# A change to a kernel

A Trainium2 kernel in raw Bass. Each change is traced through the code before it is run; then its result is given, and at the end why.

## The inputs

From the reference program:

~~~python
D_MODEL = 1024
BATCH = 1
SEQ = 512
DEPTH = 1
MLSTM_HEADS = 4
MLSTM_WIDTH = D_MODEL
MLSTM_VDIM = MLSTM_WIDTH // MLSTM_HEADS
MLSTM_QKDIM = MLSTM_VDIM // 2
MLSTM_CONV = 4
MLSTM_CHUNK = 64
S5_WIDTH = D_MODEL // 2
S5_GROUP = 16
S5_GROUPS = S5_WIDTH // S5_GROUP
S5_STATE = 64
S5_DT_MIN = 1e-3
S5_DT_MAX = 1e-1
FFN_HIDDEN = ((8 * D_MODEL // 3 + 127) // 128) * 128
FFN_CONV = 3
ALPHA = (2.0 * DEPTH) ** 0.25
BETA = (8.0 * DEPTH) ** -0.25
LN_EPS = 1e-5
IN_SIZES = (MLSTM_WIDTH, MLSTM_WIDTH, MLSTM_HEADS, MLSTM_HEADS, S5_WIDTH, D_MODEL, D_MODEL)
IN_WIDTH = sum(IN_SIZES)
IN_SPLITS = tuple(int(s) for s in np.cumsum(IN_SIZES)[:-1])
F_OFF = 2 * MLSTM_WIDTH + MLSTM_HEADS
_first_inputs = first_inputs
_narrow_inputs = first_inputs
D_MIX = D_MODEL
ATT_HEADS = 8
HEAD_DIM = 64
D_ATT = ATT_HEADS * HEAD_DIM
D_CONV = D_MIX - D_ATT
DILATED_PATTERNS = ((128, 1), (512, 4), (2048, 16))
ROPE_THETA = 500000.0
ROT_DIM = HEAD_DIM // 4
CONV_WIDTH = 31
def setup_inputs(seed=0):
    out = dict(first_inputs(seed))
    for name, value in second_inputs(seed + 1).items():
        if name != "x":
            out[name + "_2"] = value
    return out
def setup_inputs(seed=0):
    import zlib
    import numpy as np
    out = dict(_drawn_inputs(seed))
    spreads = {}
    factors = {'mem_2': 4.172,
     'norm_mix_g_2': 8.0,
     'conv_b_2': 8.0,
     'conv_ln_g_2': 8.0,
     'conv_ln_b_2': 8.0,
     'norm_x_g_2': 8.0,
     'norm_mem_g_2': 8.0,
     'w_xq_2': 4.916,
     'w_xk_2': 4.942,
     'w_xv_2': 3.941,
     'w_xo_2': 3.923,
     'norm_mlp_g_2': 37.452,
     'norm_final_g_2': 7.784}
    for name, (base, spread) in spreads.items():
        noise = np.random.default_rng([zlib.crc32(name.encode()), seed]).standard_normal(out[name].shape)
        drawn = base * np.exp(spread * noise) if base else spread * noise
        out[name] = __import__('jax').numpy.asarray(drawn.astype(out[name].dtype))
    for name, factor in factors.items():
        out[name] = (out[name] * factor).astype(out[name].dtype)
    return out
~~~

## The kernel

This version passes the check below. Parts that the changes do not touch are left out, as marked.

~~~python
import concourse.bass as bass
from concourse import mybir
from contextlib import ExitStack
import math
import numpy as np
F32 = mybir.dt.float32
F32R = mybir.dt.float32r
ALU = mybir.AluOpType
ACT = mybir.ActivationFunctionType
AX = mybir.AxisListType
P = 128
S = 512
TT = S // P
D = 1024
KD = D // P
H1 = 4
VD = D // H1
# ... lines 18 to 23 left out
US = S5W // P
NG = S5W // S5G
LC = 8
NC = S // LC
FFH = ((8 * D // 3 + 127) // 128) * 128
FT = FFH // P
# ... lines 30 to 39 left out
DA = H2 * HD2
AT = DA // P
CW = 31
HALO = (CW - 1) // 2
NMEM = 256
MT = NMEM // P
# ... lines 46 to 52 left out
NEG = -1e30
# ... lines 54 to 62 left out
COL_AT, NCOL = {}, 0
# ... lines 64 to 68 left out
        self.sem, self.by, self.n = sem, by, 0
        self.open = order is None
        keys = () if order is None else range(order) if isinstance(order, int) else order
        self.at = {key: by * (i + 1) for i, key in enumerate(keys)}
    def up(self, key=0):
        self.n += self.by
        if self.open:
            self.at[key] = self.n
        assert self.at[key] == self.n, key
        return self.sem, self.by
# ... lines 79 to 85 left out
        self.whole, self.name = whole, name
    def up(self, key=0):
        return self.whole.up((self.name, key))
# ... lines 89 to 92 left out
        return self.whole.sem, max(v for (name, _), v in self.whole.at.items() if name == self.name)
class Waits:
    def __init__(self, engine, done):
        self.engine, self.done, self.n, self.seen = engine, done, 0, {}
    def wait_ge(self, sem, value):
        if self.seen.get(id(sem), 0) < value:
            self.seen[id(sem)] = value
            self.engine.wait_ge(sem, value)
    def step(self):
        self.n += 1
        return self.done, 1
    def settle(self):
        if self.n:
            self.wait_ge(self.done, self.n)
        return self.engine
def part_4(buf, a, b, c):
    return buf[:, 0:a * b * c].rearrange("p (a b c) -> p a b c", a=a, b=b)
def part(buf, at, *shape):
    n = 1
    for s_ in shape:
        n *= s_
    v = buf[:, at:at + n]
    if len(shape) == 2:
        return v.rearrange("p (a b) -> p a b", a=shape[0])
    if len(shape) == 3:
        return v.rearrange("p (a b c) -> p a b c", a=shape[0], b=shape[1])
    return v
def build(nc, io, out):
    with ExitStack() as ctx:
        def sem(name):
# ... lines 123 to 131 stand in the diff
        bank = [ctx.enter_context(nc.psum_tensor(f"bank{i}", [P, 512], F32)) for i in range(8)]
        ctx.enter_context(nc.Block())
        BASE, END = 16512, 229344
        assert nc.sbuf_base <= BASE
        def place(name, at, shape, dt=F32):
# ... lines 137 to 141 left out
        NRAW, NSPL, BW, NSCR = 3, 3, 1024, 3
        x_tok = place("x_tok", 0, [TT, D])
        h_hi = place("h_hi", 4096, [KD, S], F32R)
        h_lo = place("h_lo", 8192, [KD, S], F32R)
# ... lines 146 to 150 left out
        ones = place("ones", 22072, [P])
        causal = place("causal", 22200, [P])
        scr = place("scr", 22328, [NSCR, 512])
        half = place("half", 23864, [4, KD])
        mod = place("mod", 23896, [4 * KD])
        stats = place("stats", 23928, [16, 6])
        mv = place("mv", 24024, [16, 2])
        sm = place("sm", 24056, [8, 16])
        aeT = place("aeT", 24184, [TT, 36])
        grow = place("grow", 24328, [D])[:, :]
        X = 25352
        xmT = place("xmT", X, [KD, S])
        xcT = place("xcT", X + 4096, [KD, S])
        usys = place("usys", X + 8192, [KD * S])
        s5a = place("s5a", X + 12288, [15568])
# ... lines 166 to 168 left out
        xn1 = part(s5a, 4096, TT, D)
# ... lines 170 to 184 left out
        pads = [part(grow, 512 * i, 512).rearrange("p (j g c) -> p j g c", g=2, c=S5G) for i in range(2)]
        iota = aeT[:, :, :].rearrange("p a b -> p (a b)")[:, 0:NC]
        us_d, ys_d, k_d = (nc.dram_tensor(f"{n}_rows", (S5W, w), F32, kind="Internal").ap() for n, w in (("us", S), ("ys", S), ("k", LC * S5G)))
        usT = part(usys, 0, US, S)
        U5 = part(usys, KD * S // 2, NG, NC)
        ysT = part(usys, KD * S // 2, US, S)
# ... lines 191 to 198 stand in the diff
        v_tok = place("v_tok", X + 20480, [TT, H1, VD + 2])
        rows = place("rows", X + 24608, [6, S])
        rows8, sel = rows[:, 2, :], rows[:, 4, :]
        q_all, k_all = part(usys, 0, H1, S), part(usys, H1 * S, H1, S)
# ... lines 203 to 210 left out
        xn2 = flat_branch.rearrange("p (t d) -> p t d", t=TT)
# ... lines 212 to 216 left out
        mn_hi = place("mn_hi", X + 23760, [KD, NMEM], F32R)
        mn_lo = place("mn_lo", X + 21712, [KD, NMEM], F32R)
        mem_tok = part(flat_branch, 0, MT, D)
# ... lines 220 to 234 left out
        band = part(aa, 12800, TT, S)
# ... lines 236 to 252 left out
        def col(name, i=0, n=1, p0=0, p1=P):
            at = COL_AT[name] + i
            return cols[p0:p1, at:at + n]
        c_act = sm[:, 7, 0:KD]
# ... lines 257 to 286 left out
        MIX_HEAD, MIX_TAIL = [(c, g) for c in range(2) for g in (0, 2)], [(c, g) for c in range(2) for g in (4, 6)]
# ... lines 288 to 315 left out
        ORDER = list(BLOCKS)
        INDEX = {key: i for i, key in enumerate(ORDER)}
        SLOT = {("mix", 1, 4): 3, ("mix", 1, 6): 4, ("fd1", 1, FH - 1): 5, ("fd1", 1, 8): 6}
        BEFORE, AHEAD, held, turn_ = {}, [], {}, 0
        for key in ORDER:
# ... lines 321 to 336 left out
        for n, (p_, kk) in enumerate(ADA_ORDER):
            ADA_STEPS.setdefault(first_ga + ADA_FROM + n // 2, []).append((p_, kk))
        for kk in range(KD):
# ... lines 340 to 355 left out
        for r_, (key, parts) in enumerate(STREAM):
            seen[r_ % NRAW] += 16 * len(parts)
            RAW_AT[key], RAW_SLOT[key] = (raw_loaded[r_ % NRAW], seen[r_ % NRAW]), r_ % NRAW
        def views(buf, slot, parts):
            at, res = 0, []
# ... lines 361 to 366 left out
        def slot_views(bufs, key):
            at, res = 0, []
            for _, a, b in BLOCKS[key]:
                res.append(bufs[SLOT[key]][:, at:at + a * b].rearrange("p (a b) -> p a b", a=a))
                at += a * b
            return res
        TAGS = ["x", "hd0", "hd1", "hd2", "hd3", "mem", "m0", "m0n", "m1", "m1n", "f0", "f0n", "f1", "f1n", "cv", "w0", "w1", "c0", "c1", "z0", "z1"]
        HI = [(h, i) for h in range(H1) for i in range(TT)]
# ... lines 375 to 382 stand in the diff
        ys_rows_out, ys_in = signal("ys_rows_out", LC, 16), signal("ys_in", 1, 16)
# ... lines 384 to 396 stand in the diff
        turned = signal("turned")
        ada_col = signal("ada_col_done")
# ... lines 399 to 410 left out
        hi_set = signal("w_hi_set", ORDER)
# ... lines 412 to 415 left out
        c_set = signal("c_set", 1)
# ... lines 417 to 424 left out
        s5_mul = signal("s5_mul", [(hf, n) for hf in range(2) for n in range(4)])
        x5_set = signal("s5_states_set", [(hf, i) for hf in range(2) for i in range(2)])
# ... lines 427 to 433 stand in the diff
        mod_set = signal("mod_set", [0, 1, 3, 4])
# ... lines 435 to 441 stand in the diff
        fd_r, ud_r = (fd0_r, fd1_r), (ud0_r, ud1_r)
        us_out = signal("us_out", US)
# ... lines 444 to 467 left out
        mem_norm = signal("mem_normed", MT)
        xk_out = signal("xk_out", KD)
        gp_zero = signal("gp_zero", 1)
        fg_out, f_cv, f_gelu, fv_mul = (signal(n, FT) for n in ("fg_out", "f_conv", "f_gelu", "fv_mul"))
# ... lines 472 to 490 left out
        bank_at, freed, sums_free, taps_free = {}, [None] * 8, {}, []
        turn = {"acc": 0, "misc": 0}
        XV_BANKS = [(0, 4), (1, 5)]
        ring = {"acc": [0, 1, 2, 3], "misc": [4, 5, 6, 7]}
        def take(which, key, free):
            turn[which] = (turn[which] + 1) % len(ring[which])
            b = bank_at[key] = ring[which][turn[which]]
            if freed[b]:
                pe.wait_ge(*freed[b])
            freed[b] = free
            return bank[b]
        def at(hi, lo, i, t=None):
            s_ = slice(0, hi.shape[2]) if t is None else slice(t * P, (t + 1) * P)
            return hi[:, i, s_], lo[:, i, s_]
        def block(key):
            pe.wait_ge(*lo_made[key])
            return list(zip(slot_views(W_HI, key), slot_views(W_LO, key)))
        def product(key, ps, wv, kt, hi, lo, ready):
            for i in range(kt):
                rh, rl = at(hi, lo, i)
                pe.wait_ge(*ready[i])
                te.matmul(ps, wv[0][:, i, :], rh, start=(i == 0), stop=False)
                te.matmul(ps, wv[0][:, i, :], rl, start=False, stop=False)
                last = te.matmul(ps, wv[1][:, i, :], rh, start=False, stop=(i == kt - 1))
            last.then_inc(*gemm.up(key))
        def feature(key, hi, lo, ready, free, n=S):
# ... lines 517 to 522 stand in the diff
            gn = min(2, kt - g)
            for i in range(gn):
                pe.wait_ge(*ready[g + i])
            for t, b in enumerate(banks):
                if g == 0 and freed[b]:
                    pe.wait_ge(*freed[b])
                for i in range(gn):
# ... lines 530 to 533 left out
                    last = te.matmul(bank[b][:, :], al, wv[0][:, i, :], start=False, stop=final)
# ... lines 535 to 541 left out
        def tail(stage, kt, chains, hi, lo, ready, free):
            for t in range(TT):
                for c, chain in enumerate(chains):
                    b = 4 * c + t
                    for n, (g, key, part_) in enumerate(chain):
                        wv = block(key)[part_]
                        for i in range(min(2, kt - g)):
# ... lines 549 to 552 left out
                            last = te.matmul(bank[b][:, :], al, wv[0][:, i, :], start=False, stop=n == len(chain) - 1 and g + i + 1 >= min(kt, g + 2))
                    last.then_inc(*tile_done.up((stage, c, t)))
                    freed[b] = free(c, t)
        def block_over(key):
            if gemm.at.get(key) is not None:
                return gemm[key]
            stage, c, _ = key
            return tile_done[stage, c, max(t for s_, c_, t in tile_done.at if s_ == stage and c_ == c)]
        def transpose(key, srcs, free, which="misc"):
            ps = take(which, key, free)
# ... lines 563 to 568 stand in the diff
            for f in range(KD):
                last = te.matmul(ps[:, f:f + 1], grow[:, f * P:(f + 1) * P], ones[:, 0:1], start=True, stop=True)
            last.then_inc(*ada_col.up(part_))
        def row_sums(part_):
            pe.wait_ge(*ada_sum[part_])
            for j in range(2):
                ps = take("misc", ("ada", part_, j), g_set[part_, j])
                te.matmul(ps[:, :], ones[:, :], grow[:, j * 512:(j + 1) * 512], start=True, stop=True).then_inc(*ada_row.up((part_, j)))
# ... lines 577 to 592 stand in the diff
                pe.wait_ge(*g5_set.all)
                pe.wait_ge(*pad_set.all)
                for j in range(NST):
                    J, q = divmod(j, 4)
                    o = ps[32 * q:32 * q + 32, J * P:(J + 1) * P]
                    for i in range(2):
                        last = te.matmul(o, pads[i][:, j, :, :].rearrange("p g c -> p (g c)"), G5[i][:, j, 0:LC, :].rearrange("p d c -> p (d c)"), start=(i == 0), stop=(i == 1), tile_position=(0, 32 * q))
                last.then_inc(*s5_k.up())
# ... lines 601 to 604 left out
            def s5_inputs():
                pe.wait_ge(*us_chunks_in.all)
                pe.wait_ge(*mt_out.all)
                for hf in range(2):
                    for i in range(2):
                        ps = take("misc", ("w5", hf, i), s5_mul[hf, 2 * i + 1])
                        for a in range(8):
                            j = 8 * hf + a
                            for g in range(2):
                                gs = slice(64 * g, 64 * g + 64)
                                last = te.matmul(ps[gs, a * NC:(a + 1) * NC], BT5[i][:, j, gs], U5[:, 2 * j + g, :], start=True, stop=True, tile_position=(0, 64 * g))
# ... lines 616 to 696 left out
            for h in range(H1):
# ... lines 698 to 706 left out
                W = WS[h % 2]
                for i in range(TT):
                    ps = take("misc", ("hv", h, i), hm_out[h, i])
                    pe.wait_ge(*s_mul[h, i])
                    for j in range(i + 1):
                        last = te.matmul(ps[:, 0:VD + 2], W[:, j, i * P:(i + 1) * P], v_tok[:, j, h, :], start=(j == 0), stop=(j == i))
# ... lines 713 to 720 left out
            for n, (kind, m) in enumerate(ORDER[first_ga:first_ga + 2 * KD]):
# ... lines 722 to 726 left out
                else:
                    feature(("ya", m), g_hi, g_lo, [g_ls[i] for i in range(KD)], ya_mul[m])
                if n == ADA_FROM + 5:
# ... lines 730 to 744 stand in the diff
                feature(("xk", m), mn_hi, mn_lo, [mn_ls[i] for i in range(KD)], xk_out[m], NMEM)
            ring["acc"], turn["acc"] = [0, 1, 2, 3], 3
# ... lines 747 to 761 stand in the diff
                    for c in range(2):
                        for g in range(0, FH, 2):
                            token(("fd0", c, g), FH, act_hi, act_lo, [act_ls[i] for i in range(FH)], lambda c, t: fd0_r[c, t])
            a_ready = [act_ls[FH + i] for i in range(FH)]
            freed[6:8] = [ada_sum[5]] * 2
# ... lines 767 to 787 left out
            def att_scores(h):
                for i in range(TT):
                    ps = take("misc", ("as", h, i), at_max[h, i])
# ... lines 791 to 882 left out
        def ps_of(key):
            return bank[bank_at[key]]
        made = {"hi": 0, "pool": 0}
# ... lines 886 to 907 left out
        def act_norm(tag, xs, outs, at_, row, rms, names):
            act.wait_ge(*scale_set[tag])
            for t, (x, o) in enumerate(zip(xs, outs)):
                shift = 0.0 if rms else sm[:, row + 2, at_ + t:at_ + t + 1]
                sc.activation(o, x, ACT.Identity, bias=shift, scale=sm[:, row + 1, at_ + t:at_ + t + 1]).then_inc(*xn_set.up(names[t]))
        def act_load_rows(dst, src, signal_):
            sc.dma_start(dst, src.partition_broadcast(P)).then_inc(*signal_)
        def turn_biased(stage, f, hi, scale, bias, func, sv_sig, hi_sig, lo_sig, n=S):
            sv = scr[:, f % NSCR, 0:n]
            act.wait_ge(*turned[stage, f])
            if f >= NSCR:
                act.wait_ge(*lo_sig[f - NSCR])
# ... lines 920 to 925 stand in the diff
        def scalar():
            act.wait_ge(*const_in.all)
            sc.activation(c_act, col("c", 0, KD), ACT.Silu).then_inc(*c_set.up())
            sc.activation(s5v[:, 0, :], col("log_dt", 0, NST), ACT.Exp).then_inc(*s5_act.up("dt"))
# ... lines 930 to 932 left out
            sc.activation(pw5[:, 0:288], pw5[:, 288:576], ACT.Sin, scale=SIN_SCALE).then_inc(*s5_act.up("cs"))
            act_root("x", TT, 0, 0)
            act_norm("x", [x_tok[:, t, :] for t in range(TT)], [xn1[:, t, :] for t in range(TT)], 0, 0, False, ["x0", "x1", "x2", "x3"])
# ... lines 936 to 942 stand in the diff
                sc.activation(usT[:, m, :].rearrange("p (t k) -> p k t", t=LC), ps_of(("us", m))[:, :].rearrange("p (k t) -> p k t", t=LC), ACT.Identity, bias=col("b_us", m)).then_inc(*us_out.up(m))
                act.wait_ge(*us_out[m])
                sc.dma_start(us_d[m * P:(m + 1) * P, :], usT[:, m, :]).then_inc(*us_rows_out.up(m))
            def s5_kernel():
                act.wait_ge(*s5_k[0])
                act.wait_ge(*h1_lo.all)
                sc.activation(K5, ps_of("k5")[:, :], ACT.Copy).then_inc(*k5_out.up())
# ... lines 950 to 1061 left out
            def decays(h):
                W = WS[h % 2]
# ... lines 1064 to 1092 left out
            for kind, m in ORDER[first_ga:first_ga + 2 * KD]:
                high_ahead(kind, m)
                sv = scr[:, m % NSCR, :]
                if kind == "ga":
# ... lines 1097 to 1107 left out
                    if m == 2:
                        act.wait_ge(*turned["hm", KD - 1])
                        for i, src in enumerate((io["b_ada"][0, 2 * D:3 * D], io["ln1_gain"][0], io["ln1_bias"][0])):
                            act_load_rows(part(rows_m, D * i, D), src, rows1_in.up(i))
                else:
                    act.wait_ge(*y_mix[m])
                    sc.activation(y_hi[:, m, :], sv, ACT.Copy, scale=0.5).then_inc(*y_hs.up(m))
                    if m == 3:
# ... lines 1116 to 1128 stand in the diff
            norm_pair("m0", xn2, 0, ["m0", "m1"], False)
            for m in range(KD):
                act.wait_ge(*gemm["xk", m])
                sc.activation(xkT[:, m, :], ps_of(("xk", m))[:, 0:NMEM], ACT.Copy).then_inc(*xk_out.up(m))
                high_to(INDEX["xk", m] + 3)
                if m == 2:
                    act_root("m1", 2, 2, 0)
                if m == 6:
                    norm_pair("m1", xn2, 2, ["m2", "m3"], False)
# ... lines 1138 to 1144 stand in the diff
            for k_ in range(2):
                for m in range(k_ * FH, (k_ + 1) * FH):
                    i, f = m % 2, m - k_ * FH
                    high_ahead("fg", m)
                    act.wait_ge(*gemm["fg", m])
                    if m >= 2:
                        act.wait_ge(*f_cv[m - 2])
                    sc.activation(gp[i][:, 2:S + 2], ps_of(("fg", m))[:, :], ACT.Copy).then_inc(*fg_out.up(m))
# ... lines 1153 to 1240 left out
            norm_tiles("w0", xn4, 0, ["w0", "w1"])
            norm_tiles("w1", xn4, 2, ["w2", "w3"])
# ... lines 1243 to 1275 left out
            norm_tiles("c0", xn5, 0, ["c0", "c1"])
            norm_tiles("c1", xn5, 2, ["c2", "c3"])
# ... lines 1278 to 1298 left out
        def low_part(hi_sig, f, lo, src, scale, hi, lo_sig):
            dve.wait_ge(*hi_sig[f])
            ve.scalar_tensor_tensor(lo, src, scale, hi.bitcast(F32), ALU.mult, ALU.subtract).then_inc(*lo_sig.up(f))
# ... lines 1302 to 1319 left out
        def inverse(tag, v, y, t_, done=None):
# ... lines 1321 to 1351 left out
        def add_tile(stage, c, t, taken, last=True):
# ... lines 1353 to 1358 left out
        def add_gated(stage, c, t, scale, taken=None):
            s_ = slice(c * 512, (c + 1) * 512)
            x, z = x_tok[:, t, s_], bank[t if taken else 4 * c + t][:, :]
            dve.wait_ge(*tile_done[stage, c, t])
            ve.tensor_tensor(z, z, grow[:, s_], ALU.mult).then_inc(*dve.step())
            dve.settle()
            if taken:
                ve.scalar_tensor_tensor(x, x, scale, z, ALU.mult, ALU.add).then_inc(*taken.up((c, t)))
            else:
                ve.scalar_tensor_tensor(z, x, scale, z, ALU.mult, ALU.add).then_inc(*dve.step())
                dve.settle().bn_stats(stats[:, 2 * t + c, :], z).then_inc(*dve.step())
        def ada_add(p_, kk, wv, mark):
# ... lines 1371 to 1381 stand in the diff
                for free in sums_free[p_]:
                    dve.wait_ge(*free)
            else:
                dve.settle()
                dve.wait_ge(*ada_step[p_, kk - 1])
            for j in range(2):
                s_ = slice(j * 512, (j + 1) * 512)
                done = dve.step() if j == 0 else ada_sum.up(p_) if kk == KD - 1 else ada_step.up((p_, kk))
# ... lines 1390 to 1399 left out
        def ada_columns(p_, at_, plus1):
            dve.wait_ge(*ada_col[p_])
            ve.scalar_tensor_tensor(mod[:, at_:at_ + KD], ps_of(("ada", p_))[:, 0:KD], plus1, col("b_ada", at_, KD), ALU.add, ALU.add).then_inc(*mod_set.up(p_))
        def ada_rows(p_, rows_, rows_in):
            dve.wait_ge(*ada_row[p_, 1])
            dve.wait_ge(*rows_in.all)
            for j in range(2):
                s_ = slice(j * 512, (j + 1) * 512)
                ve.scalar_tensor_tensor(grow[:, s_], ps_of(("ada", p_, j))[:, :], 1.0, rows_[:, s_], ALU.add, ALU.add).then_inc(*g_set.up((p_, j)))
        def vector():
            V = lambda i: s5v[:, i, :]
            lre, lim = col("lam_re", 0, NST), col("lam_im", 0, NST)
            DT, TH, FR, T0, T1, DEN, ZR, ZI, T2, F8 = range(10)
            dve.wait_ge(*const_in.all)
            for i, nm in enumerate(("b_om", "b_ga", "b_gb", "mgain")):
                ve.tensor_scalar(half[:, i, :], col(nm, 0, KD), 0.5, None, ALU.mult).then_inc(*half_set.up(i))
# ... lines 1416 to 1422 stand in the diff
                ve.tensor_scalar(t, v, ROUND, ROUND, ALU.add, ALU.subtract).then_inc(*dve.step())
                dve.settle()
# ... lines 1425 to 1466 left out
            for i in range(2):
                dve.wait_ge(*turned["c5", i])
# ... lines 1469 to 1472 left out
            dve.wait_ge(*x_in.all)
            row_stats(0, TT, x_tok)
# ... lines 1475 to 1487 stand in the diff
                pw = [v[:, :, 0:n].unsqueeze(3).broadcast_to(shape) for v in A9]
                tmp = part_4(tmp5, NST, n, S5G)
                for i, (p_, q_) in enumerate((((0, 0), (1, 1)), ((0, 1), (1, 0)))):
                    dve.settle().tensor_tensor(dst[i], xs[p_[0]], pw[p_[1]], ALU.mult).then_inc(*dve.step())
                    if i > 0:
                        dve.wait_ge(*done[i - 1])
                    ve.tensor_tensor(tmp, xs[q_[0]], pw[q_[1]], ALU.mult).then_inc(*dve.step())
                    dve.settle()
                    if i == 0:
                        ve.tensor_tensor(dst[i], dst[i], tmp, ALU.subtract).then_inc(*done.up(i))
# ... lines 1498 to 1589 left out
            def diagonals(h):
                W = WS[h % 2]
# ... lines 1592 to 1596 left out
            def weighted(h):
                W = WS[h % 2]
# ... lines 1599 to 1626 left out
            for h in range(H1):
# ... lines 1628 to 1638 left out
                for i in range(TT):
                    dve.wait_ge(*hv_mm[h, i])
                    ps = ps_of(("hv", h, i))
# ... lines 1642 to 1653 left out
            for n, (kind, m) in enumerate(ORDER[first_ga:first_ga + 2 * KD]):
# ... lines 1655 to 1665 left out
                if n == ADA_FROM + 6:
                    ada_columns(3, 2 * KD, 0.0)
                if n == ADA_FROM + 10:
                    ada_columns(4, 3 * KD, 1.0)
                if (kind, m) == ("ya", 5):
                    dve.wait_ge(*mem_in.all)
# ... lines 1672 to 1684 stand in the diff
                for t in (at_, at_ + 1):
                    for c in range(2):
# ... lines 1687 to 1694 stand in the diff
                    w_ = lambda j: col("fconv_w", j * FT + m)
                    dve.wait_ge(*fg_out[m])
                    if m >= 2:
                        dve.wait_ge(*act_ls[m - 2])
                    ve.tensor_scalar(cv[i], gp[i][:, 0:S], w_(0), col("fconv_b", m), ALU.mult, ALU.add).then_inc(*dve.step())
# ... lines 1700 to 1705 left out
                    ve.tensor_tensor(cv[i], cv[i], ps_of(("fv", m))[:, :], ALU.mult).then_inc(*fv_mul.up(m))
# ... lines 1707 to 1843 left out
            for k_ in range(2):
                for m in range(k_ * UH, (k_ + 1) * UH):
                    i, f = m % 2, m - k_ * UH
                    rl, sq = rel[:, 2 * i, :], rel[:, 2 * i + 1, :]
# ... lines 1848 to 1851 left out
                for c, t in CTT:
                    add_tile(f"ud{k_}", c, t, ud_r[k_], last=k_ == 1)
                    if k_ == 1 and c == 1 and t % 2 == 1:
# ... lines 1855 to 1858 left out
                        dve.wait_ge(*gfin_in.all)
                        for u in (t - 1, t):
                            ve.scalar_tensor_tensor(x_tok[:, u, :], x_tok[:, u, :], sm[:, 5, u:u + 1], grow, ALU.mult, ALU.mult).then_inc(*fin.up(u))
        def pool_low_to(i):
            while made["pool"] <= min(i, len(ORDER) - 1):
                key = ORDER[made["pool"]]
                s_, n = SLOT[key], size(key)
                pool.wait_ge(*hi_set[key])
                gp_.tensor_tensor(W_LO[s_][:, 0:n], raw[:, RAW_SLOT[key], 0:n], W_HI[s_][:, 0:n].bitcast(F32), ALU.subtract).then_inc(*lo_made.up(key))
# ... lines 1868 to 1874 stand in the diff
            pool.wait_ge(*ys_rows_out.all)
            gp_.memset(rows[:, 0:2, :], 0.0).then_inc(*rows_zero.up())
            gp_.memset(v_tok[:, :, :, VD:VD + 2], 1.0).then_inc(*v_ones.up())
            pool_low_to(INDEX["fg", 0] + 1)
            pool.wait_ge(*turned["h2", KD - 1])
# ... lines 1880 to 1882 left out
            pool.wait_ge(*turned["h3", KD - 1])
            gp_.memset(upad[:, :, 0:HALO], 0.0).then_inc(*pool.step())
            gp_.memset(upad[:, :, HALO + S:S + 2 * HALO], 0.0).then_inc(*up_zero.up())
            pool_low_to(INDEX["qkv", 0, 0])
            pool.wait_ge(*lo_made[ORDER[INDEX["qkv", 0, 0]]])
            gp_.memset(qz[0][64:P, :, :], 0.0).then_inc(*pool.step())
            pool.settle().memset(qz[1][0:64, :, :], 0.0).then_inc(*qz_zero.up())
            pool_low_to(len(ORDER))
# ... lines 1891 to 1897 stand in the diff
                for d_ in range(2):
# ... lines 1899 to 1905 stand in the diff
                sy.dma_start(place_, io["w_ada"][0, rows_, p_ * D:(p_ + 1) * D].rearrange("(k p) c -> p k c", p=P)).then_inc(*ada_in[n].up())
            for r_, (key, parts) in enumerate(STREAM):
                if r_ >= NRAW:
# ... lines 1909 to 1911 left out
                    elif before[0] == "ada":
                        sp.wait_ge(*(ada_sum[before[1]] if before[2] == KD - 1 else ada_step[before[1:]]))
# ... lines 1914 to 1957 left out
    iota = np.ascontiguousarray(np.broadcast_to(np.arange(S, dtype=np.float32), (P, S)))
    sel = np.zeros((H1, H1 * P), np.float32)
# ... lines 1960 to 1966 left out
    bias = np.where(n > 0, np.log(np.maximum(n, 1)) * HD2 ** 0.5, NEG).astype(np.float32)
    band = np.ascontiguousarray(bias.reshape(TT, P, S).transpose(1, 0, 2))
# ... lines 1969 to 2006 left out
    arrays, io = {}, {}
# ... lines 2008 to 2010 left out
        io[n] = nc.dram_tensor(f"in_{n}", v.shape, _mybir.dt.from_np(v.dtype), kind="ExternalInput").ap()
# ... lines 2012 to 2015 left out
~~~

## The check

Each version is built for the chip and then run in the instruction-level simulator with its race detector on. The run must end, and the outputs must be finite and agree with the reference within bounds. A version can fail by a data race, a semaphore race, a deadlock, NaN or inf, wrong values, a read of memory that it has not written, or a refusal by the build. The simulator fills memory that was never written with NaN and refuses most reads of bytes that still belong to an earlier tile.

## Change 1, to the kernel above

~~~diff
--- before.py
+++ after.py
@@ -123,9 +123,9 @@
             return ctx.enter_context(nc.semaphore(name))
         def signal(name, order=None, by=1):
             return Signal(sem(name), order, by)
-        def stages(name, **orders):
+        def stages(name, by=1, **orders):
             keys = {stage: range(order) if isinstance(order, int) else order for stage, order in orders.items()}
-            whole = signal(name, [(stage, key) for stage in keys for key in keys[stage]])
+            whole = signal(name, [(stage, key) for stage in keys for key in keys[stage]], by)
             return [Stage(whole, stage) for stage in keys]
         te, sc, ve, gp_, sy = nc.tensor, nc.scalar, nc.vector, nc.gpsimd, nc.sync
         pe, act, dve, pool, sp = (Waits(e, sem(f"{n}_step")) for n, e in (("pe", te), ("act", sc), ("dve", ve), ("pool", gp_), ("sp", sy)))
@@ -191,8 +191,10 @@
         flat_xc = xcT[:, :, :].rearrange("p a b -> p (a b)")
         flat_xm = xmT[:, :, :].rearrange("p a b -> p (a b)")
         T5 = [part(flat_xc, 2048 * i, NST, LC, S5G) for i in range(2)]
-        ada_place = [(0, 0, flat_xc.rearrange("p (k c) -> p k c", c=D)), (0, 4, flat_xm.rearrange("p (k c) -> p k c", c=D)),
-                     (1, 0, part(usys, 0, 4, D)), (1, 4, part(s5a, 8704, 4, D))]
+        ada_place = [(0, 2 * i, part(buf, 2 * (i % 2) * D, 2, D)) for i, buf in enumerate((flat_xc, flat_xc, flat_xm, flat_xm))]
+        ada_place += [(1, 2 * i, part(buf, at + 2 * (i % 2) * D, 2, D)) for i, (buf, at) in enumerate(((usys, 0), (usys, 0), (s5a, 8704), (s5a, 8704)))]
+        ADA_PE, ADA_DVE = (5, 7), (0, 1, 2, 3, 4, 6)
+        ada_acc = [grow, scr[:, 0:2, :].rearrange("p a b -> p (a b)")]
         ys_hi = place("ys_hi", X + 12288, [US, S], F32R)
         ys_lo = place("ys_lo", X + 14336, [US, S], F32R)
         branch = place("branch", X + 16384, [KD, S])
@@ -375,8 +377,7 @@
         H2I = [(h, i) for h in range(H2) for i in range(TT)]
         CTT = [(c, t) for c in range(2) for t in range(TT)]
         TTC = [(c, t) for t in range(TT) for c in range(2)]
-        const_in = signal("const_in", 3, 16)
-        iota_in = signal("iota_in", 1, 16)
+        const_in = signal("const_in", 4, 16)
         s5_in = signal("s5_in", 6, 16)
         us_rows_out, us_chunks_in = signal("us_rows_out", US, 16), signal("us_chunks_in", LC, 16)
         k_rows_out, toep_in = signal("k_rows_out", 1, 16), signal("toep_in", LC, 16)
@@ -384,13 +385,7 @@
         x_in = signal("x_in", 1, 16)
         ada_in = [signal(f"ada{i}_in", 1, 16) for i in range(len(ada_place))]
         ring_in = [signal(f"ada_ring{i}_in", ADA_ORDER[i::NADA], 16) for i in range(NADA)]
-        moved = signal("f_rows_moved", 1, 16)
-        sel_in = signal("sel_in", 1, 16)
-        rows1_in = signal("rows1_in", 3, 16)
-        mem_in = signal("mem_in", 1, 16)
-        rows2_in = signal("rows2_in", 3, 16)
-        band_in = signal("band_in", 2, 16)
-        gfin_in = signal("gfin_in", 1, 16)
+        moved, sel_in, rows1_in, mem_in, rows2_in, band_in, gfin_in = stages("inputs_in", 16, moved=1, sel=1, rows1=3, mem=1, rows2=3, band=2, gfin=1)
         stored = signal("out_stored", TT, 16)
         gemm = signal("gemm_done")
         tile_done = signal("token_tile_done")
@@ -427,7 +422,7 @@
         y5_out = signal("s5_outputs_out", 4)
         var_set = signal("var_set", TAGS)
         root = signal("root_set", TAGS)
-        scale_set = signal("scale_set", ["x", "m0n", "m1n", "f0n", "f1n", "w0", "w1", "c0", "c1"])
+        scale_set = signal("scale_set", ["x", "mem", "m0n", "m1n", "f0n", "f1n", "w0", "w1", "c0", "c1"])
         xn_set = signal("xn_set", ["x0", "x1", "x2", "x3", "m0", "m1", "m2", "m3", "f0", "f1", "f2", "f3", "w0", "w1", "w2", "w3", "c0", "c1", "c2", "c3"])
         ada_sum = signal("ada_sum", [0, 1, 3, 4, 2, 5])
         ada_step = signal("ada_step", [(p_, kk) for p_ in (3, 4, 2, 5) for kk in range(KD - 1)])
@@ -435,7 +430,8 @@
         g_set = signal("g_set", [(2, 0), (2, 1), (5, 0), (5, 1)])
         h1_hi, h2_hi, h3_hi, h4_hi, h5_hi = stages("h_hi_set", h1=KD, h2=KD, h3=KD, h4=KD, h5=KD)
         h1_lo, h2_lo, h3_lo, h4_lo, h5_lo = stages("h_lo_set", h1=KD, h2=KD, h3=KD, h4=KD, h5=KD)
-        h1_sv, h2_sv, cn_sv = stages("turned_biased", h1=KD, h2=KD, cn=AT)
+        h1_sv, h2_sv, cn_sv = stages("turned_biased", h1=range(0, KD, 2), h2=range(0, KD, 2), cn=AT)
+        h1_dv, h2_dv = stages("turned_biased_by_dve", h1=range(1, KD, 2), h2=range(1, KD, 2))
         ys_hs, g_hs, y_hs, mn_hs, act_hs, xo_hs, u_hs = stages("hi_set", ys=US, g=KD, y=KD, mn=KD, act=FT, xo=KD, u=UT)
         ys_ls, g_ls, y_ls, mn_ls, act_ls, xo_ls, u_ls = stages("lo_set", ys=US, g=KD, y=KD, mn=KD, act=FT, xo=KD, u=UT)
         mix_r, fd0_r, fd1_r, out_r, xo_r, ud0_r, ud1_r = stages("tile_taken", mix=TTC, fd0=CTT, fd1=TTC, out=CTT, xo=CTT, ud0=CTT, ud1=CTT)
@@ -517,6 +513,21 @@
             ps = take("acc", key, free)
             (wv,) = block(key)
             product(key, ps[:, 0:n], wv, KD, hi, lo, ready)
+        def feature_pair(keys, hi, lo, ready, frees):
+            made = []
+            for key, free in zip(keys, frees):
+                ps = take("acc", key, free)
+                (wv,) = block(key)
+                made.append((key, ps, wv))
+            for i in range(KD):
+                rh, rl = at(hi, lo, i)
+                pe.wait_ge(*ready[i])
+                for key, ps, wv in made:
+                    te.matmul(ps[:, :], wv[0][:, i, :], rh, start=(i == 0), stop=False)
+                    te.matmul(ps[:, :], wv[0][:, i, :], rl, start=False, stop=False)
+                    last = te.matmul(ps[:, :], wv[1][:, i, :], rh, start=False, stop=(i == KD - 1))
+                    if i == KD - 1:
+                        last.then_inc(*gemm.up(key))
         def token(key, kt, hi, lo, ready, free, banks=(0, 1, 2, 3)):
             stage, c, g = key
             (wv,) = block(key)
@@ -563,6 +574,19 @@
             for i, s_ in enumerate(srcs):
                 last = te.transpose(ps[0:s_.shape[1], i * P:i * P + s_.shape[0]], s_, ident[0:s_.shape[0], 0:s_.shape[0]])
             last.then_inc(*turned.up(key))
+        def first_columns(part_):
+            ps = take("misc", ("ada", part_), mod_set[part_])
+            pe.wait_ge(*c_set.all)
+            for kk in ADA_PE:
+                n = 4 * part_ + kk // 2
+                pe.wait_ge(*ada_in[n].all)
+                for f in range(KD):
+                    te.matmul(ps[:, f:f + 1], ada_place[n][2][:, kk % 2, f * P:(f + 1) * P], c_act[:, kk:kk + 1], start=(kk == ADA_PE[0] and f == 0), stop=False)
+        def other_columns(part_):
+            pe.wait_ge(*ada_sum[part_])
+            for f in range(KD):
+                last = te.matmul(bank[bank_at["ada", part_]][:, f:f + 1], ada_acc[part_][:, f * P:(f + 1) * P], ones[:, 0:1], start=False, stop=(f == KD - 1))
+            last.then_inc(*ada_col.up(part_))
         def columns(part_):
             ps = take("misc", ("ada", part_), mod_set[part_])
             pe.wait_ge(*ada_sum[part_])
@@ -577,16 +601,27 @@
         def tensor():
             pe.wait_ge(*const_in.all)
             pe.wait_ge(*s5_in.all)
+            ring["misc"], turn["misc"] = [4, 5, 6, 1, 2, 3, 0, 7], 7
             for i in range(2):
                 transpose(("c5", i), [c_nat[i][:, J, :, :].rearrange("p a b -> p (a b)") for J in range(4)], c_turned[2 * i + 1])
             pe.wait_ge(*ones_set.all)
-            columns(0)
-            columns(1)
-            pe.wait_ge(*xn_set["x3"])
-            for f in range(KD):
-                transpose(("h1", f), [xn1[:, t, f * P:(f + 1) * P] for t in range(TT)], h1_sv[f])
+            def turn_h1(f):
+                pe.wait_ge(*xn_set["x3"])
+                transpose(("h1", f), [xn1[:, t, f * P:(f + 1) * P] for t in range(TT)], h1_lo[f])
+            first_columns(0)
+            other_columns(0)
+            for f in range(5):
+                turn_h1(f)
+            first_columns(1)
+            turn_h1(5)
+            turn_h1(6)
+            other_columns(1)
+            turn["misc"] = 7
+            turn_h1(7)
+            ring["misc"], turn["misc"] = [4, 5, 6, 7], 3
             h1_ready = [h1_lo[i] for i in range(KD)]
-            for m in range(US):
+            feature_pair([("us", 0), ("us", 1)], h_hi, h_lo, h1_ready, [us_out[0], us_out[1]])
+            for m in range(2, US):
                 feature(("us", m), h_hi, h_lo, h1_ready, us_out[m])
             def s5_kernel():
                 ps = take("misc", "k5", k5_out[0])
@@ -730,15 +765,17 @@
                     columns(3)
                 if n == ADA_FROM + 9:
                     columns(4)
-            pe.wait_ge(*mem_norm.all)
-            for f in range(KD):
-                transpose(("mn", f), [mem_tok[:, t, f * P:(f + 1) * P] for t in range(MT)], mn_ls[f])
             y_ready = [y_ls[i] for i in range(KD)]
-            for c, g in MIX_HEAD:
+            for n, (c, g) in enumerate(MIX_HEAD):
                 token(("mix", c, g), KD, y_hi, y_lo, y_ready, None, range(4 * c, 4 * c + 4))
-                if (c, g) == (0, 0):
+                if c == 0:
+                    pe.wait_ge(*mem_norm.all)
+                    for f in range(4 * n, 4 * n + 4, 2):
+                        transpose(("mn", f // 2), [mem_tok[:, t, f_ * P:(f_ + 1) * P] for f_ in (f, f + 1) for t in range(MT)], mn_ls[f + 1])
+                if (c, g) == (0, 2):
+                    freed[6:8] = [ada_sum[2]] * 2
+                    ring["misc"], turn["misc"] = [6, 7], 1
                     row_sums(2)
-                    freed[6:8] = [ada_sum[2]] * 2
             tail("mix", KD, [[(g, ("mix", c, g), 0) for c, g in MIX_TAIL if c == c_] for c_ in range(2)], y_hi, y_lo, y_ready, lambda c, t: mix_r[c, t])
             ring["acc"], turn["acc"] = [0, 4, 1, 5], 3
             for m in range(KD):
@@ -747,15 +784,18 @@
             ring["misc"], turn["misc"] = [2, 6, 3, 7], 3
             pe.wait_ge(*xn_set["m3"])
             for f in range(KD):
-                transpose(("h2", f), [xn2[:, t, f * P:(f + 1) * P] for t in range(TT)], h2_sv[f])
+                transpose(("h2", f), [xn2[:, t, f * P:(f + 1) * P] for t in range(TT)], h2_lo[f])
             ring["misc"] = [4, 5]
             turn["misc"] = 1
             sums_free[5] = freed[6:8]
             h2_ready = [h2_lo[i] for i in range(KD)]
             for k_ in range(2):
                 for n, m in enumerate(range(k_ * FH, (k_ + 1) * FH)):
-                    feature(("fg", m), h_hi, h_lo, h2_ready, fg_out[m])
-                    feature(("fv", m), h_hi, h_lo, h2_ready, fv_mul[m])
+                    if m == 0:
+                        feature_pair([("fg", 0), ("fv", 0)], h_hi, h_lo, h2_ready, [fg_out[0], fv_mul[0]])
+                    else:
+                        feature(("fg", m), h_hi, h_lo, h2_ready, fg_out[m])
+                        feature(("fv", m), h_hi, h_lo, h2_ready, fv_mul[m])
                     if k_ == 0 and 2 * n + 1 == FH + 8:
                         row_sums(5)
                 if k_ == 0:
@@ -920,6 +960,15 @@
             sc.activation(sv, ps_of((stage, f))[:, 0:n], func, bias=bias, scale=scale).then_inc(*sv_sig.up(f))
             act.wait_ge(*sv_sig[f])
             sc.activation(hi, sv, ACT.Copy).then_inc(*hi_sig.up(f))
+        def modulated(stage, f, scale, bias, sv_sig, dv_sig, hi_sig):
+            ps = ps_of((stage, f))[:, :]
+            if f % 2 == 0:
+                act.wait_ge(*turned[stage, f])
+                sc.activation(ps, ps, ACT.Identity, bias=bias, scale=scale).then_inc(*sv_sig.up(f))
+                act.wait_ge(*sv_sig[f])
+            else:
+                act.wait_ge(*dv_sig[f])
+            sc.activation(h_hi[:, f, :], ps, ACT.Copy).then_inc(*hi_sig.up(f))
         def turn_plain(stage, f, hi, scale, hi_sig, n=S):
             act.wait_ge(*turned[stage, f])
             sc.activation(hi, ps_of((stage, f))[:, 0:n], ACT.Copy, scale=scale).then_inc(*hi_sig.up(f))
@@ -936,7 +985,7 @@
             high_to(2)
             act.wait_ge(*mod_set[1])
             for f in range(KD):
-                turn_biased("h1", f, h_hi[:, f, :], mod[:, KD + f:KD + f + 1], mod[:, f:f + 1], ACT.Identity, h1_sv, h1_hi, h1_lo)
+                modulated("h1", f, mod[:, KD + f:KD + f + 1], mod[:, f:f + 1], h1_sv, h1_dv, h1_hi)
             for m in range(US):
                 high_ahead("us", m)
                 act.wait_ge(*gemm["us", m])
@@ -1116,13 +1165,18 @@
                         sc.dma_start(mem_tok, io["mem_2"][0].rearrange("(t p) d -> p t d", p=P)).then_inc(*mem_in.up())
                     if m == 5:
                         act_root("mem", MT, 0, 0)
+                        act.wait_ge(*scale_set["mem"])
+                        for t in range(MT):
+                            sc.activation(mem_tok[:, t, :], mem_tok[:, t, :], ACT.Copy, scale=sm[:, 1, t:t + 1]).then_inc(*mem_norm.up(t))
             def norm_pair(tag, xn, at_, names, rms):
                 act_root(tag + "n", 2, at_, 4)
                 act_norm(tag + "n", [x_tok[:, u, :] for u in (at_, at_ + 1)], [xn[:, u, :] for u in (at_, at_ + 1)], at_, 4, rms, names)
-            for f in range(KD):
-                turn_plain("mn", f, mn_hi[:, f, :], col("g_mem", f), mn_hs, NMEM)
-            for c, g in MIX_HEAD:
+            for n, (c, g) in enumerate(MIX_HEAD):
                 high_ahead("mix", c, g)
+                if c == 0:
+                    for f in range(4 * n, 4 * n + 4):
+                        act.wait_ge(*turned["mn", f // 2])
+                        sc.activation(mn_hi[:, f, :], ps_of(("mn", f // 2))[:, NMEM * (f % 2):NMEM * (f % 2 + 1)], ACT.Copy, scale=col("g_mem", f)).then_inc(*mn_hs.up(f))
             high_to(INDEX["xk", 0])
             act_root("m0", 2, 0, 0)
             high_to(INDEX["xk", 2])
@@ -1138,7 +1192,7 @@
             act.wait_ge(*mod_set[4])
             act.wait_ge(*y_ls.all)
             for f in range(KD):
-                turn_biased("h2", f, h_hi[:, f, :], mod[:, 3 * KD + f:3 * KD + f + 1], mod[:, 2 * KD + f:2 * KD + f + 1], ACT.Identity, h2_sv, h2_hi, h2_lo)
+                modulated("h2", f, mod[:, 3 * KD + f:3 * KD + f + 1], mod[:, 2 * KD + f:2 * KD + f + 1], h2_sv, h2_dv, h2_hi)
             for i, src in enumerate((io["b_ada"][0, 5 * D:6 * D], io["ln2_gain"][0], io["ln2_bias"][0])):
                 act_load_rows(part(rows_f, D * i, D), src, rows2_in.up(i))
             act.wait_ge(*gp_zero.all)
@@ -1371,11 +1425,18 @@
             dve.wait_ge(*mark)
             if kk > 0:
                 dve.settle()
-            done = ada_sum.up(p_) if kk == KD - 1 else dve.step()
+            acc = ada_acc[p_]
+            done = ada_sum.up(p_) if kk == ADA_DVE[-1] else dve.step()
             if kk == 0:
-                ve.tensor_scalar(grow, wv, c_act[:, 0:1], None, ALU.mult).then_inc(*done)
+                ve.tensor_scalar(acc, wv, c_act[:, 0:1], None, ALU.mult).then_inc(*done)
             else:
-                ve.scalar_tensor_tensor(grow, wv, c_act[:, kk:kk + 1], grow, ALU.mult, ALU.add).then_inc(*done)
+                ve.scalar_tensor_tensor(acc, wv, c_act[:, kk:kk + 1], acc, ALU.mult, ALU.add).then_inc(*done)
+        def modulated_low(stage, f, scale, bias, dv_sig, hi_sig, lo_sig):
+            dve.wait_ge(*turned[stage, f + 1])
+            ps = ps_of((stage, f + 1))[:, :]
+            ve.tensor_scalar(ps, ps, mod[:, scale + f + 1:scale + f + 2], mod[:, bias + f + 1:bias + f + 2], ALU.mult, ALU.add).then_inc(*dv_sig.up(f + 1))
+            for f_ in (f, f + 1):
+                low_part(hi_sig, f_, h_lo[:, f_, :], ps_of((stage, f_))[:, :], 1.0, h_hi[:, f_, :], lo_sig)
         def ada_banks(p_, kk, wv, mark):
             dve.wait_ge(*mark)
             if kk == 0:
@@ -1416,7 +1477,6 @@
             dve.wait_ge(*s5_act["dt"])
             ve.tensor_tensor(V(T0), lre, V(DT), ALU.mult).then_inc(*dve.step())
             ve.tensor_tensor(V(TH), lim, V(DT), ALU.mult).then_inc(*dve.step())
-            dve.wait_ge(*iota_in.all)
             def powers(v, n):
                 return v.unsqueeze(2).broadcast_to([P, NST, n]), iota[:, 0:n].unsqueeze(1).broadcast_to([P, NST, n])
             def wrap(v, t):
@@ -1475,13 +1535,16 @@
             row_variance("x", 0, TT, 0, LN_EPS, False)
             row_inverse("x", 0, TT, 0, shift=True)
             dve.wait_ge(*c_set.all)
-            for n, (p_, k0, place_) in enumerate(ada_place):
-                for kk in range(place_.shape[1]):
-                    ada_add(p_, k0 + kk, place_[:, kk, :], ada_in[n].all)
-                    if k0 + kk == KD - 1:
-                        ada_columns(p_, p_ * KD, float(p_))
-            for f in range(KD):
-                low_part(h1_hi, f, h_lo[:, f, :], scr[:, f % NSCR, :], 1.0, h_hi[:, f, :], h1_lo)
+            for p_ in range(2):
+                for kk in ADA_DVE:
+                    n = 4 * p_ + kk // 2
+                    ada_add(p_, kk, ada_place[n][2][:, kk % 2, :], ada_in[n].all)
+                    if p_ == 1 and kk == ADA_DVE[-2]:
+                        ada_columns(0, 0, 0.0)
+            ada_columns(1, KD, 1.0)
+            dve.wait_ge(*mod_set[1])
+            for f in range(0, KD, 2):
+                modulated_low("h1", f, KD, 0, h1_dv, h1_hi, h1_lo)
             def times_powers(dst, x, n, signs, done):
                 shape = [P, NST, n, S5G]
                 xs = [v.unsqueeze(2).broadcast_to(shape) for v in x]
@@ -1672,13 +1735,10 @@
                     row_stats(0, MT, mem_tok)
                     row_variance("mem", 0, MT, 0, EPS, True)
                     row_inverse("mem", 0, MT, 0)
-                    dve.settle()
-                    for t in range(MT):
-                        ve.tensor_scalar(mem_tok[:, t, :], mem_tok[:, t, :], sm[:, 1, t:t + 1], None, ALU.mult).then_inc(*mem_norm.up(t))
                 for step in ADA_STEPS.get(first_ga + n, []):
                     ada_own(*step)
             for f in range(KD):
-                low_part(mn_hs, f, mn_lo[:, f, :], ps_of(("mn", f))[:, 0:NMEM], col("g_mem", f), mn_hi[:, f, :], mn_ls)
+                low_part(mn_hs, f, mn_lo[:, f, :], ps_of(("mn", f // 2))[:, NMEM * (f % 2):NMEM * (f % 2 + 1)], col("g_mem", f), mn_hi[:, f, :], mn_ls)
             ada_rows(2, rows_m, rows1_in)
             dve.wait_ge(*g_set[2, 1])
             for at_ in (0, 2):
@@ -1687,8 +1747,9 @@
                         add_gated("mix", c, t, ALPHA)
                 outer_norm(f"m{at_ // 2}", at_, rows_m, rows1_in, mix_r)
                 inner_norm(f"m{at_ // 2}n", at_, LN_EPS, False)
-            for f in range(KD):
-                low_part(h2_hi, f, h_lo[:, f, :], scr[:, f % NSCR, :], 1.0, h_hi[:, f, :], h2_lo)
+            dve.wait_ge(*mod_set[4])
+            for f in range(0, KD, 2):
+                modulated_low("h2", f, 3 * KD, 2 * KD, h2_dv, h2_hi, h2_lo)
             for k_ in range(2):
                 for m in range(k_ * FH, (k_ + 1) * FH):
                     i, f = m % 2, m - k_ * FH
@@ -1868,7 +1929,9 @@
                 made["pool"] += 1
         def gpsimd():
             gp_.memset(ones[:, :], 1.0).then_inc(*ones_set.up())
+            pool_low_to(INDEX["us", 3])
             pool.wait_ge(*ada_sum[1])
+            pool.wait_ge(*ada_col[1])
             gp_.memset(toep, 0.0).then_inc(*toep_zero.up())
             pool.wait_ge(*toep_zero.all)
             pool_low_to(INDEX["gb", 0])
@@ -1891,7 +1954,7 @@
         def sync():
             for i, (dst, nm) in enumerate(((cols, "cols"), (ident, "ident"), (causal, "causal"))):
                 sy.dma_start(dst[:, :], io[nm]).then_inc(*const_in.up(i))
-            sy.dma_start(iota, io["iota"][:, 0:NC]).then_inc(*iota_in.up())
+            sy.dma_start(iota, io["iota"][:, 0:NC]).then_inc(*const_in.up(3))
             for i, nm in enumerate(("s5_b_re", "s5_b_im")):
                 sy.dma_start((b_re, b_im)[i], io[nm][0].rearrange("g p c -> (g p) c").rearrange("(j p) c -> p j c", p=P)).then_inc(*s5_in.up(i))
             for i, nm in enumerate(("s5_c_re", "s5_c_im")):
@@ -1899,7 +1962,7 @@
                     sy.dma_start(c_nat[i][:, :, d_, :], io[nm][0].rearrange("g c p -> (g c) p").rearrange("(j p) s -> p j s", p=P)).then_inc(*s5_in.up(2 + 2 * i + d_))
             sy.dma_start(x_tok[:, :, :], io["x"][0].rearrange("(t p) d -> p t d", p=P)).then_inc(*x_in.up())
             for n, (p_, k0, place_) in enumerate(ada_place):
-                if n == len(ada_place) - 1:
+                if n == len(ada_place) - 2:
                     sp.wait_ge(*turned["c5", 1])
                     sp.wait_ge(*b5_set.all)
                 rows_ = slice(k0 * P, (k0 + place_.shape[1]) * P)
~~~

### Trace

1. The diff, in order.
- `stages` gains `by`.
- `ada_place` becomes eight two-row pieces; `ADA_PE`, `ADA_DVE` and `ada_acc` (grow, scr[0:2]) are new.
- `const_in` takes iota as its fourth DMA.
- Seven input signals become stages of `inputs_in`.
- `scale_set` gains "mem". `h1_sv`/`h2_sv` keep even keys; `h1_dv`/`h2_dv` are new.
- PE gains `feature_pair`, `first_columns`, `other_columns`, a new misc ring for h1, and paired "mn" transposes between mix blocks, with `row_sums(2)` on banks 6, 7.
- ACT gains `modulated`, the mem scaling and the paired mn reads.
- DVE gains `modulated_low` and changed mn slices.
- Pool makes the us low parts before toep and waits `ada_col[1]`.
- SP's guard moves to piece 6.

2. Pieces. Pieces 0,1 are flat_xc, 2,3 flat_xm, 4,5 usys 0..4095, 6,7 s5a 8704..12799. The guard `n == len(ada_place) - 2` is n=6, and piece 7 follows it on the same SP queue. PE reads kk=5 and 7, so pieces 2,3 and then 6,7, each after `ada_in[n].all`. DVE reads 0,1,2,3,4,6. Every k is counted once.

3. Column accumulation. In `first_columns(0)` only kk=5, f=0 has start=True. It clears the bank's bits. Columns 1..7 then overwrite because their bits are clear, and kk=7 and `other_columns` add. That is the Trainium skill's PSUM idiom of one `first_mm` for several groups with disjoint columns. No other matmul enters that bank between the two halves.

4. Misc ring [4,5,6,1,2,3,0,7], turn 7. c5 takes 4,5; ada0 takes 6; h1 0..4 take 1,2,3,0,7; ada1 takes 4; h1 5 takes 5; h1 6 takes 6. Then turn=7 gives h1 7 bank 4. Could h1 6 deadlock on `mod_set[0]`? DVE issues `ada_columns(0)` after kk=4 of part 1, needing only `ada_col[0]`, which PE has already given. h1 7 waits `mod_set[1]`, which needs `other_columns(1)`, issued before it. No cycle.

5. Us blocks. The acc ring gives us0 bank 1, us1 bank 2, us2 bank 3, us3 bank 0. `freed` holds `h1_lo` 0, 1, 2, 3 respectively. `high_to(2)` covers us0 and us1, and Pool now makes their low parts before its `ada_sum[1]` wait. The pair can start.

6. `modulated`. For f=0 ACT rewrites its own bank, waits `h1_sv[0]`, then copies to h_hi. For f=1 DVE rewrites the bank and ACT waits `h1_dv[1]`. DVE's low part waits `h1_hi`, so each bank passes from engine to engine with a wait. At f=6 DVE waits `turned[h1,7]`, which comes after its own `ada_columns(1)`. Signal orders are 0,2,4,6 and 1,3,5,7, as declared. The mod scalars are covered by `mod_set[1]`, and by `mod_set[4]` for h2.

7. Scratch reuse. PE reads grow and scr in `other_columns`; DVE passes `ada_col` in `ada_columns` before going on, and ACT passes `mod_set[1]`. Pool's toep waits `ada_col[1]`, which covers PE's reads of pieces 6,7. These close.

8. `inputs_in`. Values: moved 16, sel 32, rows1 80, mem 96, rows2 144, band 176, gfin 192. rows1 and mem may be in flight together. Can DVE's rows1 wait of 80 pass early? DVE first waits `mem_in.all` = 96, the full sum, at ("ya", 5), and `ada_rows(2, ...)` comes later, so both have landed. The issue points of moved, sel, band and gfin are left out, so no fault is shown there.

9. h2. The ring [2,6,3,7] with `h2_lo` as free: h2 4 waits `h2_lo[0]`, which needs only turned 0 and 1. No cycle. `sums_free[5]` now names `h2_lo`, which DVE itself raises; the lines with DVE's part 5 steps are left out, though `row_sums(5)` falls in the later fg loop. `feature_pair` for fg0/fv0 has both blocks: ACT's `high_to(INDEX["xk", m] + 3)` at m=7 passes them, and Pool goes to fg0+1.

10. mem. ACT scales mem_tok in place after `scale_set["mem"]`. Who raises it? `row_inverse` is left out, while "mem" stands between "x" and "m0n", in code order; nothing printed contradicts a raise. DVE's statistics precede the wait. Row 1 of sm is rewritten by m0 only after DVE has waited all `mn_hs`, which follow ACT's read.

11. Paired mn. Transpose ("mn",0) places f=0 in columns 0:256 and f=1 in 256:512 of one bank; ("mn",1) holds f=2,3. The free value is `mn_ls[f + 1]`: pair 2 on the reused bank waits `mn_ls[1]`, so PE is ordered. The indices `NMEM * (f % 2)` agree on both engines.

12. Is one mn bank read by two engines at once? ACT issues, for f=0, `sc.activation(mn_hi[:, f, :], ps_of(("mn", f // 2))...)` and raises `mn_hs` for 0. It goes straight on to f=1: its wait on `turned["mn", 0]` is already met, and it reads the same bank, columns 256:512. DVE's `low_part(mn_hs, 0, ...)` needs only `mn_hs[0]` and reads columns 0:256 of that bank. Nothing orders ACT's read for f=1 against DVE's for f=0: ACT does not wait `mn_ls[0]`, and DVE does not wait `mn_hs[1]`. The same pairing returns at f=2/3, 4/5 and 6/7.

13. Legality of that overlap. The Trainium skill's PSUM page says two different engines on one bank and quadrant raise `PSUM_COLLISION`, with ScalarE-read against VectorE-read and disjoint columns included. All four quadrants are shared here. Before the change each f had a transpose of its own, and ACT's f=1 read lay in the other bank. Does DVE's earlier work separate the two? It comes before DVE's f=0 read, but gives no edge holding ACT's f=1 read away from it.

14. Mix order. After (0,2), `freed[6:8]` is `ada_sum[2]` and `row_sums(2)` takes 6,7. Tokens c=1 take 4..7 after `mn_ls` and `g_set`. DVE's mn low parts and `ada_rows(2)` do not wait for c=1. No deadlock.

15. Weighing. The ada split, the h1 bank walk and the shared input semaphore close on printed lines, apart from the omissions named. The remaining fault is the unordered ACT and DVE access to one bank in the mn pairs. Whether it is met depends on both engines reaching it together and on read pairs being counted as conflicts, so it is likely rather than certain. The forecast is a bank conflict at the mn reads.

Verdict before the run: it fails with a data race (chance of passing: 42 in 100).

### Result

The version failed with a data race.

~~~text
PsumBankConflict: PSUM bank conflict (core 0): DVE READ(bank4) and the earlier Activation READ(bank4) both use PSUM bank 4, partitions 0-31, and nothing orders them: the earlier instruction is Activation instruction #277 and engine DVE is only synchronized with Activation instructions through #276.
Prior Instruction I-8480 : ACT Activation out=[dt.float32r@mn_hi_87_set+256:[[2048, 128], [1, 256]]] in=[dt.float32@bank4_set+256:[[512, 128], [1, 256]], 0, dt.float32@cols_56_set+282:[[433, 128], [1, 1]], 0] func=ActivationFunctionType.Copy  update:S[hi_set]++1
Current Instruction I-10661 : DVE TensorScalarPtr wait:S[hi_set]>=21 out=[dt.float32r@mn_lo_88_set:[[2048, 128], [1, 256]]] in=[dt.float32@bank4_set:[[512, 128], [1, 256]], dt.float32@cols_56_set+281:[[433, 128], [1, 1]], dt.float32@mn_hi_87_set:[[2048, 128], [1, 256]]] op0=AluOpType.mult reverse0=False op1=AluOpType.subtract reverse1=False apply_transpose=False is_tensor_scalar_addr=False is_scalar_tensor_tensor=True is_tensor_tensor_scan=False negate_second_output=False  update:S[lo_set]++1
~~~

## Trying a fix

Step 12 found it: Activation #277 reads `bank4` at +256 for f=1, while DVE's f=0 low part waits only for `hi_set` 21, `mn_hs[0]`. DVE must wait for the pair's second `mn_hs`; holding ACT for `mn_ls[0]` instead would still leave DVE's f=1 read to order.

~~~diff
--- before.py
+++ after.py
@@ -1739,4 +1739,5 @@
                     ada_own(*step)
             for f in range(KD):
+                dve.wait_ge(*mn_hs[f | 1])
                 low_part(mn_hs, f, mn_lo[:, f, :], ps_of(("mn", f // 2))[:, NMEM * (f % 2):NMEM * (f % 2 + 1)], col("g_mem", f), mn_hi[:, f, :], mn_ls)
             ada_rows(2, rows_m, rows1_in)
~~~

`mn_hs[f | 1]` puts both ACT reads of a pair before both DVE reads, in all four pairs. ACT needs no `mn_ls` inside a pair, and a reused bank still waits for `mn_ls[f + 1]`, so no cycle forms. No count changes. The remaining risk is a later fault that the stop hid, chiefly `inputs_in`, where the issue points of band and gfin are left out. Chance of passing: 73 in 100.

The patched version failed with a data race.

~~~text
RaceCondition: Single-core race (core 0)
WRITE(mn_lo_88) without proper synchronization with prior op READ(ada_ring_73) which is DVE instruction #486, but this WRITE is only synchronized with DVE instructions through #485.
Prior Instruction I-10658 : DVE TensorScalarPtr wait:S[ada_step]>=21 out=[dt.float32@grow_67_set:[[1024, 128], [1, 512]]] in=[dt.float32@ada_ring_73_set+2048:[[3072, 128], [1, 512]], dt.float32@sm_65_set+119:[[128, 128], [1, 1]], dt.float32@bank6_set:[[512, 128], [1, 512]]] op0=AluOpType.mult reverse0=False op1=AluOpType.add reverse1=False apply_transpose=False is_tensor_scalar_addr=False is_scalar_tensor_tensor=True is_tensor_tensor_scan=False negate_second_output=False  update:S[dve_step]++1
[cut]
~~~

### A second try, on top of the first

The bank conflict is gone; a second fault it hid shows. The message, cut at its end, names DVE #486, part 2's last step: it waits `ada_step` 21, reads `ada_ring` at +2048, and raises only `dve_step`. A later `mn_lo` write on those bytes, likely DVE's low part for f=2 or 3, is ordered only through #485. Before the change, transpose f=2 likely waited `mn_ls[0]`, which DVE raises after #486, so writes from f=2 on were ordered through PE and ACT. Paired transposes put f=2 and 3 on the second bank, which waits for no `mn_ls`; only f=4 on inherits that order. The repair must supply DVE's own completion of #486: `ada_sum[2]`, raised by the second half of that step, covers both halves, where `dve_step` counts only the first.

~~~diff
--- before.py
+++ after.py
@@ -1738,4 +1738,5 @@
                 for step in ADA_STEPS.get(first_ga + n, []):
                     ada_own(*step)
+            dve.wait_ge(*ada_sum[2])
             for f in range(KD):
                 dve.wait_ge(*mn_hs[f | 1])
~~~

`ada_sum[2]` is raised by DVE instructions that stand before the loop, so the wait cannot deadlock, and it orders every `mn_lo` write after both reads of the last part 2 block. No count changes. What remains is the unseen: the h2 phase, and the shared `inputs_in` counts for band and gfin. Those weigh more than the patched lines. Chance of passing: 73 in 100.

The patched version passed the check.

The run confirms the two waits together; the patched version was not run on a chip. The run of try 1 stopped at another fault, so it does not show that the first wait alone clears the bank conflict in every pair; the second wait was not tried alone. They cure both faults and give up ACT's f=1 read beside DVE's f=0 read. Try 1's "would still leave DVE's f=1 read to order" is false: `low_part` already waits `mn_hs[1]`. Try 2's earlier protection, its choice of f=2 or 3 and the overlap of `mn_lo` with `ada_ring` are inferred: they rest on left-out lines, and the message is cut.

## Why change 1 failed

The rule, from the message, is that two engines may not use one bank and quadrant without an order, even for two reads of disjoint columns. In the kernel before the change each f had its own transpose in a bank taken from the ring, so ACT's next read lay in another bank.

The second rule, from the second message: a DVE write over bytes that an earlier DVE instruction read needs a wait or an explicit drain that covers that read's completion; program order on DVE is not counted by the check for such a pair. Likely a transpose's wait for an earlier `mn_ls` had carried it before the pairing.

The first fault would show on a chip if the bank reads overlap in time: the skill page measured `PSUM_COLLISION` and wrong data for ScalarE-read with VectorE-read. No run here shows whether a chip would meet the second.

The trace in hindsight. The forecast was right. Step 12 decided it.

Step 15 is false in "Whether it is met depends on both engines reaching it together": the message objects because "nothing orders them", and the waits are fixed in the code, so the missing order alone suffices. Its "The remaining fault" is false too: a second fault, DVE's `mn_lo` write over its own earlier read of `ada_ring`, showed once the first was gone. Step 11 followed the pairing for PE's reuse of a bank, but not the order that the old transposes' waits had likely given DVE.

The patched version keeps the shared input semaphore, the h1 bank walk and the split accumulation, so the doubt that step 8 left open is settled for the simulator. Steps 8, 9 and 10 rested partly on left-out lines. Step 11's "reused bank" also needs the misc ring set in lines left out.

To carry over. When several results are packed into one PSUM bank and two engines use them, check that every access of one engine is ordered, in either direction, against every access of the other to the same bank and quadrant, not only against those to the same columns. Check also which other accesses the waits for the former banks had put in order.
